# A change to a kernel

A Trainium2 kernel in raw Bass. Each change is traced through the code before it is run; then its result is given, and at the end why.

## The inputs

From the reference program:

~~~python
D_MODEL = 1024
BATCH = 1
SEQ = 512
DEPTH = 2
N_AB_LAYERS = (DEPTH + 1) // 2
N_C_LAYERS = DEPTH // 2
M_HEADS = 4
M_QK_DIM = 64
M_V_DIM = 128
M_CHUNK = 64
GATE_SOFTCAP = 15.0
G_HEADS = 4
G_K_DIM = 128
G_V_DIM = 128
G_CHUNK = 64
SHORT_CONV = 4
C_HEADS = 8
C_K_DIM = D_MODEL // C_HEADS
C_V_DIM = D_MODEL // C_HEADS
C_CHUNK = 32
D_FF = 2816
FFN_CONV = 3
EPS = 1e-6
M_QK = M_HEADS * M_QK_DIM
M_V = M_HEADS * M_V_DIM
G_QK = G_HEADS * G_K_DIM
G_V = G_HEADS * G_V_DIM
AB_SPLITS = (M_QK, M_QK, M_V, M_V, M_HEADS, M_HEADS, G_QK, G_QK, G_V, G_V, G_HEADS, G_HEADS)
AB_SPLIT_IDX = tuple(int(s) for s in np.cumsum(AB_SPLITS)[:-1])
AB_IN = sum(AB_SPLITS)
AB_MIX = M_V + G_V
C_K_TOTAL = C_HEADS * C_K_DIM
C_MIX = C_HEADS * C_V_DIM
C_IN = 2 * C_K_TOTAL + 2 * C_MIX
DEPTH_2 = 1
CHUNK = 64
HEAD_DIM = 64
POOL_WINDOWS = (2, 4, 8, 16)
POOL_WIDTH = D_MODEL // 4
POOL_GROUP = POOL_WIDTH // len(POOL_WINDOWS)
DSA_WIDTH = 3 * D_MODEL // 8
FOX_WIDTH = 3 * D_MODEL // 8
def setup_inputs(seed=0):
    out = dict(first_inputs(seed))
    for name, value in second_inputs(seed + 1).items():
        if name != "x":
            out[name + "_2"] = value
    return out
def setup_inputs(seed=0):
    import zlib
    import numpy as np
    out = dict(_drawn_inputs(seed))
    spreads = {}
    factors = {'norm_g_2': 8.0, 'pool_scale_2': 4.994, 'fox_bf_2': 3.394, 'final_g_2': 2.8}
    for name, (base, spread) in spreads.items():
        noise = np.random.default_rng([zlib.crc32(name.encode()), seed]).standard_normal(out[name].shape)
        drawn = base * np.exp(spread * noise) if base else spread * noise
        out[name] = __import__('jax').numpy.asarray(drawn.astype(out[name].dtype))
    for name, factor in factors.items():
        out[name] = (out[name] * factor).astype(out[name].dtype)
    return out
~~~

## The kernel

This version passes the check below. Parts that the changes do not touch are left out, as marked.

~~~python
from contextlib import ExitStack
import numpy as np
import concourse.bass as bass
from concourse import mybir
from concourse.alu_op_type import AluOpType as ALU
F32 = mybir.dt.float32
F32R = mybir.dt.float32r
U32 = mybir.dt.uint32
ACT = mybir.ActivationFunctionType
AX = mybir.AxisListType.X
P = 128
T = 512
NT = T // P
D = 1024
KD = D // P
# ... lines 16 to 42 left out
    def link(self, ins):
        self.n += 1
        ins.then_inc(self.sem, 1)
        self.eng.wait_ge(self.sem, self.base + self.n)
# ... lines 47 to 49 left out
        before, per_step = self.enter
# ... lines 51 to 57 left out
class Core:
# ... lines 59 to 83 left out
    def sb(self, name, shape, dtype=F32):
        return self.stack.enter_context(self.nc.sbuf_tensor(name, shape, dtype))
# ... lines 86 to 90 left out
    def load_ahead(self, sp, tiles, first=0, upto=0):
# ... lines 92 to 96 left out
    def first_loads(self, sp, tiles, first=0):
# ... lines 98 to 130 left out
    def project(self, out, j, ready=None, first=0, last=KD):
        for m in range(first, last):
            if ready:
                ready(m)
            s = slice(m * P, (m + 1) * P)
            ins = self.product(out, [x[:, s] for x in self.ws[j]], [x[:, m, :] for x in (self.uh, self.ul)], m == 0, m == KD - 1)
        return ins
# ... lines 138 to 158 left out
class Opening:
# ... lines 160 to 207 left out
    def project(self, pe, groups, ones=None):
        k = self.k
        for ms, js in groups:
            for m in ms:
                if m <= self.extra:
                    parts = 1 + self.extra if m == 0 else 1
                    w = T // parts
                    for i in range(parts):
                        pe.wait_ge(self.u_high, 1 + i if m == 0 else m + 1 + self.extra)
                        c = slice(w * i, w * i + w)
                        for j in js:
                            s = self.slots[j]
                            if m == 0:
                                self.wait_tile(pe, j)
                            for n in range(2):
                                k.nc.tensor.matmul(k.ps[s][:, c], k.ws[s][n][:, m * P:m * P + P], k.uh[:, m, c],
                                                   start=m == 0 and i == 0 and n == 0, stop=False)
                    pe.wait_ge(self.u_low, m + 1)
                    for j in js:
                        s = self.slots[j]
                        k.nc.tensor.matmul(k.ps[s][:, :], k.ws[s][0][:, m * P:m * P + P], k.ul[:, m, :], start=False, stop=False)
                    continue
                pe.wait_ge(self.u_low, m + 1)
                for j in js:
                    self.one(pe, j, m)
        for j in range(4):
            for m in (KD - 2, KD - 1):
                if j == 0:
                    pe.wait_ge(self.u_low, m + 1)
                ins = self.one(pe, j, m)
            ins.then_inc(k.proj_done, 1)
            if j == (0 if ones else 2) and not self.later:
                if ones:
                    pe.wait_ge(ones, 16)
                self.sum(pe)
# ... lines 243 to 249 left out
def load_inputs(k, gain, gate, ahead):
# ... lines 251 to 259 left out
    with nc.Block() as block:
# ... lines 261 to 283 left out
        def _(pe):
# ... lines 285 to 287 left out
            op.project(pe, [(range(4), (0, 1)), (range(4), (2, 3)), (range(4, KD - 2), range(4))], ones_loaded)
# ... lines 289 to 312 left out
        def _(dve):
# ... lines 314 to 334 left out
            ch2.link(nc.vector.tensor_tensor(t[:, 1:3, :], t[:, 1:3, :], t[:, 3:4, :].to_broadcast([P, 2, HC]), ALU.mult))
# ... lines 336 to 462 left out
def half_out(k, tag, half, gain_post, gain_next, reload=()):
# ... lines 464 to 466 left out
    moved, squared, gathered, summed, rooted, scaled, added, ln_done = (
        k.sem(f"{s}_{tag}") for s in ("moved", "squared", "gathered", "summed", "rooted", "scaled", "added", "ln_done"))
# ... lines 469 to 472 left out
    with nc.Block() as block:
# ... lines 474 to 484 left out
        def _(pe):
# ... lines 486 to 498 left out
            op.project(pe, [(range(KD - 2), range(4))])
        @block.scalar
        def _(act):
# ... lines 502 to 516 left out
            ch = Chain(act, ln_done)
# ... lines 518 to 567 left out
def half_last(k, half, gain):
# ... lines 569 to 571 left out
    added, squared, gathered, summed, rooted, ln_done, scaled, normed, stored = (k.sem(f"{s}_two") for s in (
        "added", "squared", "gathered", "summed", "rooted", "ln_done", "scaled", "normed", "stored"))
# ... lines 574 to 577 left out
    with nc.Block() as block:
# ... lines 579 to 598 left out
        def _(act):
# ... lines 600 to 608 left out
            Chain(act, ln_done).link(nc.scalar.activation(k.rstd[:, :], k.ps[0][:, :], ACT.Ln, bias=k.epsc[:, 0:1], scale=1.0 / D))
# ... lines 610 to 631 left out
def ffn(k, tag, layer, gain_next, ahead):
# ... lines 633 to 648 left out
    moved, squared, gathered, summed, rooted, scaled, added, ln_done = (
        sem(f"{s}_down{tag}") for s in ("moved", "squared", "gathered", "summed", "rooted", "scaled", "added", "ln_done"))
# ... lines 651 to 661 left out
    with nc.Block() as block:
# ... lines 663 to 684 left out
        def _(pe):
            k.go(first)
            def step(i, start):
                for s in range(4):
# ... lines 689 to 691 left out
                    elif s == 0:
                        k.project(bank(i, s)[:, :], s, None, 0, KD - 2)
                        opened.sum(pe)
                        k.project(bank(i, s)[:, :], s, None, KD - 2, KD).then_inc(k.proj_done, 1)
# ... lines 696 to 698 left out
                    k.project(bank(i, s)[:, :], s).then_inc(k.proj_done, 1)
# ... lines 700 to 714 left out
            op.project(pe, [(range(KD - 2), range(4))])
        @block.scalar
        def _(act):
# ... lines 718 to 768 left out
            ch = Chain(act, ln_done)
# ... lines 770 to 869 left out
def hgrn2(k, weights, half):
# ... lines 871 to 885 left out
    R = 4
# ... lines 887 to 899 left out
    def mask(name, lo):
        return k.c(name, lo, lo + P).rearrange("p (a l) -> p a l", a=1).to_broadcast([P, NT, P])
# ... lines 902 to 909 left out
    with nc.Block() as block:
# ... lines 911 to 924 left out
        def _(pe):
            early_products = [(j, m) for j in range(KD - 1) for m in range(4)]
            def project(h, lo, hi):
                for n in range(lo, hi):
                    s, m = n // KD, n % KD
                    if m == 0:
                        k.wait_split(pe, 4 * h + s)
                        if h > 1 or s:
                            pe.wait_ge((f_taken, q_taken, g_taken, v_ready)[s], h)
                    ins = k.project((b_o if h == 1 and s == 0 else k.ps[s])[:, :], s, None, m, m + 1)
                    if m == KD - 1:
                        ins.then_inc(k.proj_done, 1)
# ... lines 937 to 944 left out
            def fill(h, n):
                if h == 0:
                    project(1, slots_first[n], slots_first[n + 1])
                elif h < H - 1:
                    project(h + 1, slots_next[n], slots_next[n + 1])
# ... lines 950 to 962 left out
            def core(h):
                if h == 0:
                    project(1, 0, slots_first[0])
# ... lines 966 to 1160 left out
        def _(dve):
            ch = Chain(dve, ch_dve)
            def diff(h, l):
                b = LEVELS[l]
                g = G[:, :].rearrange("p (n b) -> p n b", b=2 * b)
                ref = g[:, :, b - 1:b].to_broadcast([P, T // (2 * b), 2 * b])
# ... lines 1167 to 1201 left out
            def decay_keys(h):
                if h:
                    dve.wait_ge(kd_ready, h)
                nc.vector.tensor_tensor(chunks(kdf), chunks(G), chunks(G)[:, :, P - 1:P].to_broadcast([P, NT, P]), ALU.subtract).then_inc(g_ready, 1)
# ... lines 1206 to 1291 left out
def mlstm(k, weights, ahead):
# ... lines 1293 to 1298 left out
    R = sb("gate_rows", [HA, 11, T], F32)
    A = sb("decay_rate", [HA, 1], F32)
    r_i, r_f, r_a, r_b, r_sp, r_F, r_Aa, r_M, r_e, r_abs, r_G = (R[:, i, :] for i in range(11))
    acc, vraw, on, bcm = (sb(f"m_{s}", [P, T], F32) for s in "acc v_raw on M".split())
    bcms = sb("m_M_next", [P, H - 1, T], F32)
    rows = nc.dram_tensor("row_scratch", (3 * HA, T), F32).ap()
# ... lines 1305 to 1334 left out
    with nc.Block() as block:
        @block.sync
        def _(sp):
            def spread_rows(out, kind, first, done):
                n = HA - first
                src = rows[kind * HA + first:(kind + 1) * HA, :].rearrange("(a h) t -> a h t", a=1).to_broadcast([P, n, T])
# ... lines 1341 to 1360 left out
        def _(pe):
            def project(h, s, lo=0, hi=KD):
                bank = b_qk(h) if s == 0 else k.ps[s]
                if lo == 0:
                    k.wait_split(pe, 3 * h + s)
                    if s == 0 and h == 1:
                        pe.wait_ge(raw_taken, 1)
                    elif s == 0:
                        pe.wait_ge(convolved, h - 1)
                    elif s == 3:
                        pe.wait_ge(convolved, H)
                    else:
                        pe.wait_ge(og_taken if s == 1 else v_ready, h)
                for m in range(lo, hi):
                    ins = k.product(bank[:, :], [x[:, m * P:(m + 1) * P] for x in k.ws[s]], [x[:, m, :] for x in (k.uh, k.ul)],
                                    m == 0, m == KD - 1)
                    if m == KD - 1:
                        ins.then_inc(k.proj_done, 1)
# ... lines 1379 to 1405 left out
            def body(h):
# ... lines 1407 to 1409 left out
                def fill(count):
                    for _ in range(min(count, len(units))):
                        g, s, m = units.pop(0)
                        project(g, s, m, m + 1)
# ... lines 1414 to 1448 left out
            project(1, 0)
            turn_v(0)
            project(1, 1)
# ... lines 1452 to 1454 left out
            project(1, 2)
# ... lines 1456 to 1459 left out
        def _(act):
# ... lines 1461 to 1535 left out
            ch.link(nc.scalar.activation(r_sp, r_f, ACT.Exp, scale=-CAP))
# ... lines 1537 to 1582 left out
        def _(dve):
# ... lines 1584 to 1675 left out
            ch.link(nc.vector.tensor_copy(r_f, raw[32:32 + HA, :]))
            nc.vector.tensor_scalar(r_f, r_f, gb(1), 1.0 / CAP, ALU.add, ALU.mult)
# ... lines 1678 to 1683 left out
            ch.link(nc.vector.tensor_tensor_scan(r_F, r_sp, r_sp, 0.0, ALU.add, ALU.max))
            ch.link(nc.vector.scalar_tensor_tensor(r_Aa, r_i, CAP, r_F, ALU.mult, ALU.add))
            ch.link(nc.vector.tensor_tensor_scan(r_M, r_Aa, r_Aa, 0.0, ALU.max, ALU.max))
            nc.vector.tensor_tensor(r_e, r_F, r_M, ALU.subtract).then_inc(m_rows, 1)
# ... lines 1688 to 1711 left out
def delta(k, weights, out_tiles):
# ... lines 1713 to 1748 left out
    def mask(name, lo=0, n=NT):
        return k.c(name, lo, lo + P).rearrange("p (a l) -> p a l", a=1).to_broadcast([P, n, P])
# ... lines 1751 to 1760 left out
    with nc.Block() as block:
# ... lines 1762 to 1779 left out
        def _(pe):
            def project(s, h, lo, hi):
                for m in range(lo, hi):
                    if m == 0:
                        k.wait_split(pe, seq[s, h])
                        if s == 3:
                            pe.wait_ge(gate_taken, h)
                        elif s == 2:
                            pe.wait_ge(kdb_ready, h + 1)
                        elif h == 1:
                            if s:
                                pe.wait_ge(qk_conv, 1)
                        else:
                            pe.wait_ge(at_ready if s else masked, h)
                    bank = qk1[s][0] if s < 2 and h == 1 else k.ps[s]
                    ins = k.product(bank[:, :], [x[:, m * P:(m + 1) * P] for x in k.ws[s]], [x[:, m, :] for x in (k.uh, k.ul)],
                                    m == 0, m == KD - 1)
                    if m == KD - 1:
                        ins.then_inc(k.proj_done, 1)
# ... lines 1799 to 1884 left out
            def body(h):
                n, f = h + 1, h + 2
                def fill(l, i):
# ... lines 1888 to 1890 left out
                    if n == 1 and l in (1, 2):
                        lo = 2 + 2 * l + i
                        project(3, n, lo, lo + 1)
                    if 1 < n < H and l <= 3:
                        lo = 2 * l + i
                        project(3, n, lo, lo + 1)
                    if l > 4:
                        lo = 2 * (2 * (l - 5) + i)
                        if f < H:
                            project(0, f, lo, lo + 2)
                def fill_chunk(c):
                    if f < H:
                        project(*((1, f) if c < 2 else (2, n)), 4 * (c % 2), 4 * (c % 2) + 4)
                    elif n < H:
                        project(2, n, 2 * c, 2 * c + 2)
# ... lines 1906 to 1938 left out
            project(0, 1, 0, KD)
            project(1, 1, 0, 4)
            norms(0)
            project(1, 1, 4, KD)
            keys(0)
            project(3, 1, 0, 4)
# ... lines 1945 to 2271 left out
                state(h, 1)
                if f < H:
                    take(f, 1)
                state(h, 2)
                if f < H:
                    convolve(f, 1)
                dve.wait_ge(o_done, h + 1)
                nc.vector.tensor_copy(on[:, :], b7[:, :]).then_inc(on_ready, 1)
            nc.vector.memset(epsp[:, :], EPS * P).then_inc(eps_set, 1)
            for i in range(2):
                take(0, i)
            convolve(0, 0)
            convolve(0, 1)
            take(1, 0)
            decays(0)
            take_gate(0)
            convolve(1, 0)
            unit(0)
            take(1, 1)
            convolve(1, 1)
            scores(0)
            for h in range(H):
                body(h)
            out(H - 1)
            out_tiles.low(dve, KD - 1)
    k.count({s: H for s in range(4)})
HI, DI = 8, 32
HF = 6
DH = 64
TOPK = 128
NEG = -3e38
OFF = [0, P, 3 * P, 6 * P, 10 * P]
@phase
def shared_inputs(k, weights, pool_w, ahead):
    nc = k.nc
    sem, sb = k.sem, k.sb
    rows = sb("s_rows", [HI, 4, T], F32)
    iq = sb("s_iq", [P, 2, T], F32)
    ik = sb("s_ik", [P, T], F32)
    ik_ready = sem("s_ik_ready")
    pv, pg, pp, pw = (sb("s_" + s, [P, 2, n], F32) for s, n in (("pv", T), ("pg", T), ("pp", T), ("pw", P)))
    s2 = sb("s_sum", [P, 2, T], F32)
    iw = sb("s_iw", [P, NT, HI], F32)
    sc = k.bias
    NW = 7
    k.opened()
    gate_taken, pg_taken = sem("s_gate_taken"), sem("s_pg_taken")
    forget_rows = nc.dram_tensor("forget_scratch", (HF, T), F32).ap()
    forget_out, forget_in = sem("s_forget_out"), sem("s_forget_in")
    pair_taken, pair_gate = sem("s_pair_taken"), sem("s_pair_gate")
    (pw_loaded, pool_used, bank_free, rows_taken, ln_done, f_ready, turned, iw_ready, dots_done, relu_ready,
     relu_used, pool_ready, pool_done, ch_dve, ch_act, ch_pool) = (sem("s_" + s) for s in (
         "pw_loaded pool_used bank_free rows_taken ln_done f_ready turned iw_ready dots_done relu_ready "
         "relu_used pool_ready pool_done ch_dve ch_act ch_pool").split())
    def order(p):
        if p < NW:
            return p % 4, p, p - 4
        return p - NW, (NW + 1 + p - NW if p < NW + 3 else NW), (p - 3 if p < NW + 3 else 3)
    def slot(n):
        return n % 4 if n < NW + 4 else n - NW - 4
    def pooling(eng, ch, i):
        src, wins = pv[:, i, :], 2 + 2 * i
        have = src
        for n in range(wins):
            d, dst = 1 << n, s2[:, n % 2, :]
            eng.tensor_copy(dst[:, 0:d], have[:, 0:d])
            ch.link(eng.tensor_tensor(dst[:, d:], have[:, d:], have[:, 0:T - d], ALU.add))
            have = dst
        rc = k.c("rcount", i * T, (i + 1) * T)
        for half in range(2):
            r = slice(64 * half, 64 * half + 64)
            ins = eng.tensor_tensor(pp[r, i, :], s2[r, half, :], rc[r], ALU.mult)
        ch.link(ins)
        eng.tensor_tensor(pp[:, i, :], pp[:, i, :], src, ALU.subtract).then_inc(pool_ready, 1)
    items = [(t, h) for t in range(1, NT) for h in range(HI)]
    r_f, r_n, r_F, r_w = (rows[:, i, :] for i in range(4))
    with nc.Block() as block:
        @block.sync
        def _(sp):
            sp.dma_start(pw[:, :, :], pool_w).then_inc(pw_loaded, 16)
# ... lines 2352 to 2362 stand in the diff
            def project(lo, hi):
                for n, m in (divmod(i, KD) for i in range(lo, hi)):
                    s, split, free = order(n)
                    if m == 0:
                        k.wait_split(pe, split)
                        pe.wait_ge(*((bank_free, free) if free else (gate_taken, 1)))
                    ins = k.project(k.ps[s][:, :], s, first=m, last=m + 1)
                    if m == KD - 1:
                        ins.then_inc(k.proj_done, 1)
            project(4 * KD, 5 * KD)
            pe.wait_ge(iw_ready, 1)
            for t in range(NT):
                ins = nc.tensor.transpose(k.ps[7][:, t * HI:(t + 1) * HI], r_w[:, t * P:(t + 1) * P], k.c("ident", 0, HI)[0:HI, :])
            ins.then_inc(turned, 1)
            pe.wait_ge(ik_ready, 2)
            pe.wait_ge(bank_free, 2)
            for n, (t, h) in enumerate(items):
                if n == 3:
                    pe.wait_ge(iw_ready, 2)
                if n >= 4:
                    pe.wait_ge(relu_used, n - 3)
                r = slice(DI * (h % 4), DI * (h % 4) + DI)
                nc.tensor.matmul(k.ps[4 + n % 4][:, 0:(t + 1) * P], iq[r, h // 4, t * P:(t + 1) * P], ik[r, 0:(t + 1) * P],
# ... lines 2386 to 2398 stand in the diff
            def high(n):
                if n >= 4:
                    k.wait_product(act, n - 4)
                k.split_high(act, slot(n), n // 4 if n < NW + 4 else 3)
            nc.scalar.preload_act_table_set(LNEXP)
            act.wait_ge(rows_taken, 1)
            ch.link(nc.scalar.activation(r_n[0:HF], r_n[0:HF], ACT.Exp, scale=-1.0))
            nc.scalar.activation(r_n[0:HF], r_n[0:HF], ACT.Ln, bias=1.0).then_inc(ln_done, 1)
            high(6)
            high(7)
            for n, (t, h) in enumerate(items):
                act.wait_ge(dots_done, n + 1)
                dots = k.ps[4 + n % 4][:, 0:(t + 1) * P]
                nc.scalar.activation(dots, dots, ACT.Relu).then_inc(relu_ready, 1)
                if n in (2, 11, 19):
                    high(NW + 1 + (2, 11, 19).index(n))
            for i in range(2):
                act.wait_ge(bank_free, 5 + i)
                nc.scalar.activation(pg[:, i, :], pg[:, i, :], ACT.Silu).then_inc(pg_taken, 1)
            high(NW + 4)
            high(NW + 5)
            act.wait_ge(pair_taken, 3)
            nc.scalar.activation(k.gate0[:, :], k.g_raw[:, :], ACT.Silu).then_inc(pair_gate, 1)
            nc.scalar.preload_act_table_set(LNEXP)
        @block.gpsimd
        def _(pool):
            for n in range(6, NW + 6):
                k.split_low(pool, slot(n), n, other=n == 6)
                if n == 8:
                    pool.wait_ge(bank_free, 3)
                    pooling(nc.gpsimd, Chain(pool, ch_pool), 0)
        @block.vector
        def _(dve):
            ch = Chain(dve, ch_dve)
            def take(n, out, done=bank_free):
                k.wait_product(dve, n)
                nc.vector.tensor_tensor(out, k.ps[order(n)[0]][:, :], k.rn[:, :], ALU.mult).then_inc(done, 1)
            take(0, ik[:, :], gate_taken)
            dve.wait_ge(gate_taken, 1)
            nc.vector.tensor_scalar(r_f[0:HF], ik[0:HF, :], k.p("foxb", 0)[0:HF], None, ALU.add)
            nc.vector.tensor_scalar(r_w, ik[32:32 + HI, :], HI ** -0.5, None, ALU.mult).then_inc(iw_ready, 1)
            dve.wait_ge(iw_ready, 1)
            ch.link(nc.vector.scalar_tensor_tensor(r_n[0:HF], r_f[0:HF], -1.0, r_f[0:HF], ALU.mult, ALU.max))
            nc.vector.tensor_scalar(r_f[0:HF], r_f[0:HF], -1.0, 0.0, ALU.mult, ALU.max).then_inc(rows_taken, 1)
            dve.wait_ge(rows_taken, 1)
            for a, b in ((0, 64), (32, 96)):
                nc.vector.tensor_copy(ik[a:a + DI, :], ik[b:b + DI, :]).then_inc(ik_ready, 1)
            for i in range(2):
                take(1 + i, iq[:, i, :])
            dve.wait_ge(turned, 1)
            nc.vector.tensor_copy(iw[:, :, :], k.ps[7][:, 0:NT * HI].rearrange("p (t h) -> p t h", h=HI)).then_inc(iw_ready, 1)
            dve.wait_ge(iw_ready, 2)
            for n, (t, h) in enumerate(items):
                dve.wait_ge(relu_ready, n + 1)
                s, r, w = sc[:, OFF[t]:OFF[t + 1]], k.ps[4 + n % 4][:, 0:(t + 1) * P], iw[:, t, h:h + 1]
                if h == 0:
                    nc.vector.tensor_scalar(s, r, w, None, ALU.mult).then_inc(relu_used, 1)
                else:
                    dve.wait_ge(relu_used, n)
                    nc.vector.scalar_tensor_tensor(s, r, w, s, ALU.mult, ALU.add).then_inc(relu_used, 1)
# ... lines 2459 to 2472 stand in the diff
            for n, out in enumerate((k.q0, k.k0, k.g_raw)):
                take(NW + n, out[:, :], pair_taken)
            for i in range(2):
                dve.wait_ge(pool_done, i + 1)
                dve.wait_ge(pg_taken, i + 1)
                nc.vector.scalar_tensor_tensor(k.y[:, i, :], k.ps[6 + i][:, :], k.p("pscale", i), pg[:, i, :], ALU.mult, ALU.mult).then_inc(pool_used, 1)
            dve.wait_ge(forget_in, 16)
    k.count({0: 2, 1: 2, 2: 2, 3: 1}, split=4)
class Choice:
    def __init__(self, k, done):
        self.k, self.done, self.n = k, done, 0
        self.m8 = k.sb("choice_max8", [P, NT, 8], F32)
        self.steps = [(kind, t) for r in range(TOPK // 8) for kind in range(2) for t in range(1, NT)]
    def some(self, dve, n):
        nc = self.k.nc
        for kind, t in self.steps[self.n:self.n + n]:
            s, m = self.k.bias[:, OFF[t]:OFF[t + 1]], self.m8[:, t, :]
            if self.n >= NT - 1:
                dve.wait_ge(self.done, self.n - NT + 2)
            ins = nc.vector.match_replace(s, m, s, NEG) if kind else nc.vector.max(m, s)
            ins.then_inc(self.done, 1)
            self.n += 1
    def finish(self, dve):
        nc, bias = self.k.nc, self.k.bias
        self.some(dve, len(self.steps))
        dve.wait_ge(self.done, self.n)
        nc.vector.tensor_copy(bias[:, 0:P], self.k.c("chunkdiag")).then_inc(self.done, 1)
        nc.vector.tensor_scalar(bias[:, P:OFF[4]], bias[:, P:OFF[4]], NEG / 2, -BIG, ALU.is_gt, ALU.mult).then_inc(self.done, 1)
        dve.wait_ge(self.done, self.n + 2)
@phase
def attention(k, fox_weights, dsa_weights, half):
    nc = k.nc
    sem, sb = k.sem, k.sb
    NF, NI = HF // 2, 2 * NT
    NP = 2 * NF
    R = 4
    items = [(a, t) for t in reversed(range(NT)) for a in range(2)]
    qs, ks, gates = ([first, sb(f"a_{s}1", [P, T], F32)] for first, s in ((k.q0, "q"), (k.k0, "k"), (k.gate0, "gate")))
    vraw = sb("a_v_raw", [P, T], F32)
    vp = k.sq
    pads_zeroed = sem("a_pads_zeroed")
    graw = k.g_raw
    L = sb("a_logits", [P, R, T], F32)
    PT = sb("a_probsT", [P, 2, T], F32)
    st = sb("a_stats", [P, NI, 4], F32)
    taken = [sem(f"a_{s}_taken") for s in ("q", "k", "g", "v")]
    (v_turned, v_copied, gate_done, st_done, logits_ready, max_ready, exp_done, inverted, p_ready, turned, pt_ready, pv_done, y_ready, masked) = (
        sem(f"a_{s}") for s in (
            "v_turned v_copied gate_done st_done logits_ready max_ready exp_done inverted p_ready turned pt_ready pv_done y_ready masked").split())
    choice = Choice(k, sem("choice_done"))
    b_s, b_t, b_o = k.ps[4:6], k.ps[6], k.ps[7]
    def weights(i, s):
        return fox_weights[4 * i + s, :, :] if i < NF else dsa_weights[4 * (i - NF) + s, :, :]
    def y_tile(i):
        return k.y[:, 5 + i if i < NF else 2 + i - NF, :]
    def by_keys(x):
        return x.rearrange("p (c l) -> p c l", l=P)
    def padded(a):
        return by_keys(vp[:, a, :])
    with nc.Block() as block:
        @block.sync
        def _(sp):
            more = k.first_loads(sp, [weights(0, s) for s in range(4)])
            for s in range(more, 4):
                k.wait_split(sp, (s + 1) % 4)
                k.load(sp, s, weights(1, s))
            for i in range(2, NP):
                for s in range(4):
                    k.wait_split(sp, 4 * i - 4 + s)
                    k.load(sp, s, weights(i, s))
            for s in range(4):
                k.wait_split(sp, 4 * NP - 4 + s)
                half.load(sp, s)
            for s in range(4):
                half.wait_tile(sp, s)
                half.load(sp, 4 + s)
        @block.tensor
        def _(pe):
            def project(i, lo, hi):
                for n in range(lo, hi):
                    s, m = divmod(n, KD)
                    if m == 0:
                        k.wait_split(pe, 4 * i + s)
                        if s == 3:
                            pe.wait_ge(v_copied, i)
                        elif i > 1:
                            pe.wait_ge(taken[s], i - 1)
                    ins = k.project(k.ps[s][:, :], s, first=m, last=m + 1)
                    if m == KD - 1:
                        ins.then_inc(k.proj_done, 1)
# ... lines 2563 to 2600 left out
            def body(i):
                nxt = i < NP - 1
                if nxt:
                    project(i + 1, 0, 8)
# ... lines 2605 to 2609 left out
                for n in range(NI):
                    if nxt:
                        project(i + 1, 8 + 3 * n, 11 + 3 * n)
# ... lines 2613 to 2713 left out
        def _(dve):
# ... lines 2715 to 2730 left out
            def body(i):
# ... lines 2732 to 2735 left out
                for n, (a, t) in enumerate(items):
# ... lines 2737 to 2745 left out
                    b = k.fb[:, 2 * i + a, 0:w] if fox else k.bias[:, OFF[t]:OFF[t + 1]]
# ... lines 2747 to 2771 left out
def program(nc, a):
# ... lines 2773 to 2793 left out
    with ExitStack() as s:
        k.fb = s.enter_context(nc.sbuf_tensor("forget_bc", [P, HF, T], F32))
# ... lines 2796 to 2799 left out
        half = Halves(k, "two", a["out2"], ORDER2, HF, own=own)
# ... lines 2801 to 2853 left out
    cut = lambda lo, n: w[:, lo:lo + n]
# ... lines 2855 to 2894 left out
~~~

## The check

Each version is built for the chip and then run in the instruction-level simulator with its race detector on. The run must end, and the outputs must be finite and agree with the reference within bounds. A version can fail by a data race, a semaphore race, a deadlock, NaN or inf, wrong values, a read of memory that it has not written, or a refusal by the build. The simulator fills memory that was never written with NaN and refuses most reads of bytes that still belong to an earlier tile.

## Change 1, to the kernel above

~~~diff
--- before.py
+++ after.py
@@ -2352,11 +2352,10 @@
             for n, tile in enumerate(ahead):
                 k.wait_split(sp, 4 + n if n < 3 else NW - 2 + n)
                 k.load(sp, n % 3, tile)
-                if n == 2:
-                    sp.wait_ge(f_ready, 1)
-                    sp.dma_start(forget_rows, r_F[0:HF, :]).then_inc(forget_out, 16)
-                    sp.wait_ge(forget_out, 16)
-                    sp.dma_start(k.fb[:, :, :], forget_rows.rearrange("(a h) t -> a h t", a=1).to_broadcast([P, HF, T])).then_inc(forget_in, 16)
+            sp.wait_ge(f_ready, 1)
+            sp.dma_start(forget_rows, r_F[0:HF, :]).then_inc(forget_out, 16)
+            sp.wait_ge(forget_out, 16)
+            sp.dma_start(k.fb[:, :, :], forget_rows.rearrange("(a h) t -> a h t", a=1).to_broadcast([P, HF, T])).then_inc(forget_in, 16)
             k.ahead = len(ahead) + 1
         @block.tensor
         def _(pe):
@@ -2386,13 +2385,12 @@
                                  start=True, stop=True, tile_position=(DI * (h % 4), 0)).then_inc(dots_done, 1)
                 if n % 4 == 3:
                     project(5 * KD + n - 3, 5 * KD + n + 1)
-            project((NW + 1) * KD, (NW + 3) * KD)
+            project((NW + 1) * KD, (NW + 4) * KD)
             pe.wait_ge(pw_loaded, 16)
             pe.wait_ge(pool_ready, 2)
             pe.wait_ge(relu_used, len(items))
             for i in range(2):
                 nc.tensor.matmul(k.ps[6 + i][:, :], pw[:, i, :], pp[:, i, :], start=True, stop=True).then_inc(pool_done, 1)
-            project((NW + 3) * KD, (NW + 4) * KD)
         @block.scalar
         def _(act):
             ch = Chain(act, ch_act)
@@ -2459,14 +2457,13 @@
                 if h == HI - 1:
                     dve.wait_ge(relu_used, n + 1)
                     ch.link(nc.vector.tensor_tensor(s[:, t * P:], s[:, t * P:], k.c("chunkdiag"), ALU.add))
-                if n == 5:
-                    dve.wait_ge(ln_done, 1)
-                    ch.link(nc.vector.tensor_tensor(r_f[0:HF], r_f[0:HF], r_n[0:HF], ALU.add))
-                    nc.vector.tensor_tensor_scan(r_F[0:HF], r_f[0:HF], r_f[0:HF], 0.0, ALU.add, ALU.max).then_inc(f_ready, 1)
                 if n in (3, 11, 19):
                     i = (3, 11, 19).index(n)
                     take(3 + i, (pv[:, 0, :], pv[:, 1, :], pg[:, 0, :])[i])
             take(6, pg[:, 1, :])
+            dve.wait_ge(ln_done, 1)
+            ch.link(nc.vector.tensor_tensor(r_f[0:HF], r_f[0:HF], r_n[0:HF], ALU.add))
+            nc.vector.tensor_tensor_scan(r_F[0:HF], r_f[0:HF], r_f[0:HF], 0.0, ALU.add, ALU.max).then_inc(f_ready, 1)
             dve.wait_ge(bank_free, 4)
             dve.wait_ge(pool_ready, 1)
             pooling(nc.vector, ch, 1)
~~~

### Trace

1. The diff, hunk by hunk.
   - Sync: the two forget DMAs (`r_F` to `forget_rows`, then `forget_rows` to `k.fb`) move from the n == 2 trip of the `ahead` loop to after the loop. Semaphores: `f_ready`, `forget_out`, `forget_in`.
   - PE: product 10 (`(NW + 3) * KD` to `(NW + 4) * KD`, bank `k.ps[3]`) moves ahead of the `pw_loaded`, `pool_ready` and `relu_used` waits and of the two pool matmuls into `k.ps[6]` and `k.ps[7]`.
   - DVE: the `ln_done` wait, the linked add into `r_f` and the scan into `r_F` move from trip n == 5 of the items loop to after `take(6, ...)`.

2. Numbers for the products. NW = 7 and KD = 8. `order(p)` gives (bank, split, free): p=4 (0,4,0), p=5 (1,5,1), p=6 (2,6,2), p=7 (0,8,4), p=8 (1,9,5), p=9 (2,10,6), p=10 (3,7,3). `items` has 3 × 8 = 24 entries. In the PE loop, n=3 and 7 run product 5, n=11 and 15 run product 6, n=19 and 23 run product 7. The new call runs products 8, 9 and 10, so every product still runs once and in ascending order.

3. Can product 10 overwrite a bank still being read? It writes `k.ps[3]`, previously filled by product 3. `take(3 + i, ...)` at DVE n=3 reads that bank. `bank_free` gets 1 and 2 from the `iq` takes, and 3 from `take(3)`. Product 10 starts with `pe.wait_ge(bank_free, 3)`. Only default `take` calls increment `bank_free`, all on DVE, so value 3 means the read of `k.ps[3]` has completed. Besides, product 9 has already waited for 6.

4. Is its weight split in place? It needs split 7. ACT issues `high(7)` before the items loop, and Pool's loop issues `split_low` for 7 as its second trip. No reload of slot 3 is printed: sync loads `n % 3`, that is slots 0 to 2, and `slot(11)`, `slot(12)` are 0 and 1. The weight for product 10 therefore stays put at either position.

5. Does an earlier product 10 disturb waits on `proj_done`? The increments stay in product order 7, 8, 9, 10. DVE's `take(NW + n)` needs 7 to 9, `high(11)` needs 7 and `high(12)` needs 8. The body of `wait_product` is left out, but no product's place in the sequence changed. The result in `k.ps[3]` is not read in this phase; `k.ps[6]` and `k.ps[7]` are different banks, so nothing there meets it.

6. Could PE now block where it formerly did not? Before the pool matmuls PE needs splits 8, 9, 10 and 7, and `bank_free` up to 6. Value 6 comes from `take(6, pg[:, 1, :])`, which needs product 6, finished at PE n=15. Splits 8, 9, 10 come from ACT `high` at n=2, 11, 19, needing products 4, 5 and 6: finished before the loop, after n=7, and after n=15. Pool pauses after split 8 for `bank_free` 3, given at DVE n=3. Nothing in this chain needs `pool_done`, so products 8 to 10 complete and PE reaches the pool waits.

7. Does `pool_ready` 2 still arrive? Pool gives the first after `bank_free` 3. DVE gives the second after `take(6)`, the moved block, `bank_free` 4 and `pool_ready` 1. The moved block's only wait on another engine is `ln_done`. That is signalled by ACT's Ln, issued before `high(6)` and needing only `rows_taken`, which DVE raises before the items loop. The path to the second increment contains no PE wait on itself.

8. Sync. Its trips wait for splits 4, 5, 6, then 8, 9, ... (`NW - 2 + n` with n=3 is 8). The old n == 2 trip blocked later loads on `f_ready`; now they go out without it. The length of `ahead` is not printed. None of these waits depends on `forget_in`. Splits 11 and 12 need trips 3 and 4, which now precede the forget DMAs, so they come no later. After the loop `sp.wait_ge(f_ready, 1)` is met by the DVE scan, which lies before every DVE wait on `pool_done`. DVE's final `dve.wait_ge(forget_in, 16)` comes after the scan. No cycle appears: scan, sync's two DMAs, final DVE wait.

9. Are the DMAs still ordered? The first reads `r_F` only after `f_ready`, attached to the scan that writes it. The second reads DRAM only after `sp.wait_ge(forget_out, 16)`. The Trainium skill's DMA page states that only the full 16 means all data landed and that the same queue does not order a DMA that reads what an earlier DMA wrote; here each semaphore has one DMA and the full wait. Loads queued in front cannot falsify either wait, since the forget semaphores are named only here. `k.fb` is held by `program` and is read in `attention`, after DVE has waited `forget_in` 16.

10. Do `r_f` and `r_n` survive until the later read? `rows` slices 0 to 3 are `r_f`, `r_n`, `r_F`, `r_w`. After `rows_taken`, ACT writes only `r_n[0:HF]`, finished at `ln_done`. PE reads only `r_w`. Between n == 5 and the new place DVE writes `sc`, `pv` and `pg`. The values are the same, and every row read was written: `r_f[0:HF]` by the `ALU.max` tensor_scalar behind `rows_taken`, `r_n` by Ln.

11. Same-engine hazards in the moved block. The VectorE page says the DRAIN does not make a read after a write safe without a wait. The add goes through `ch.link`, which increments and waits, so the scan reads a finished `r_f`. `take(6)` before it writes `pg[:, 1, :]`, disjoint. After the scan come two waits and `pooling`, touching `pv`, `s2`, `pp`; `r_F` is not read there. Both tensor inputs of the add and the scan start at partition 0, so the quadrants match.

12. Did the removed n == 5 block order anything else? Its link waits for its own add, and the accumulations do not rely on it. The accumulation at n=6 has its own `dve.wait_ge(relu_used, n)`, and the n=7 diagonal add waits `relu_used` 8. `ch` is a counter advanced in issue order by one engine; links still follow that order, whichever place the add takes. PE, ACT and Pool never wait on `ch_dve` in the printed lines.

13. PSUM at the pool matmuls: `pe.wait_ge(relu_used, len(items))` still guards banks 6 and 7 against the last DVE reads, and ACT's Relu on those banks precedes each such read through `relu_ready`. Product 10 touches neither. DVE's reads of banks 0, 1, 2 in `take(7..9)` may overlap PE writing bank 3, 6 or 7, which are other banks.

14. Weighing: no fault was found in order, data or progress. The riskiest accesses are the later DMA of `r_F` and the earlier write of `k.ps[3]`; `sp.wait_ge(f_ready, 1)` closes the first, `bank_free` with free = 3 the second. What remains open is the hidden body of the load and split helpers. The forecast is that the version passes.

Verdict before the run: it passes the check (chance of passing: 95 in 100).

### Result

The version passed the check. It also gave the right result on a Trainium2 chip.

## Why change 1 passed

A near version deadlocked:

~~~text
DeadlockException: Deadlock detected!
simulate(): machine quiescent with 34 timeline(s) still parked — deadlock:
  core 0 I-10559: parked on SemWait { wait: SyncWait { sync_type: semaphore, id: 134, ant_name: Some("s_f_ready"), wait_mode: sem_ge_imm, wait_value: Some(1), wait_reg: None }, receive_overhead_ns: 0 }
  core 0 I-10703: parked on SemWait { wait: SyncWait { sync_type: semaphore, id: 139, ant_name: Some("s_relu_used"), wait_mode: sem_ge_imm, wait_value: Some(13), wait_reg: None }, receive_overhead_ns: 29 }
[cut]
~~~

From that version to this one:

~~~diff
--- before.py
+++ after.py
@@ -2353,8 +2353,8 @@
                 k.wait_split(sp, 4 + n if n < 3 else NW - 2 + n)
                 k.load(sp, n % 3, tile)
-                sp.wait_ge(f_ready, 1)
-                sp.dma_start(forget_rows, r_F[0:HF, :]).then_inc(forget_out, 16)
-                sp.wait_ge(forget_out, 16)
-                sp.dma_start(k.fb[:, :, :], forget_rows.rearrange("(a h) t -> a h t", a=1).to_broadcast([P, HF, T])).then_inc(forget_in, 16)
+            sp.wait_ge(f_ready, 1)
+            sp.dma_start(forget_rows, r_F[0:HF, :]).then_inc(forget_out, 16)
+            sp.wait_ge(forget_out, 16)
+            sp.dma_start(k.fb[:, :, :], forget_rows.rearrange("(a h) t -> a h t", a=1).to_broadcast([P, HF, T])).then_inc(forget_in, 16)
             k.ahead = len(ahead) + 1
         @block.tensor
~~~

The riskiest point is where sync waits for the scan. The DVE scan now follows all 24 items and `take(6, pg[:, 1, :])`, so every weight load that those items need must be issued before `sp.wait_ge(f_ready, 1)`. The dedent puts that wait after the `ahead` loop.

The near version ran the wait in each trip. Trip 0 loaded slot 0, then sync parked on `s_f_ready` at 1. Slot 1 was not reloaded, so `high(9)`, called on ACT after the Relu of n=11, very likely could not finish; the helper bodies are not printed. `relu_ready` then stops at 12 and DVE stops after n=11 with `relu_used` at 12. PE at n=16 runs `pe.wait_ge(relu_used, n - 3)`, a wait for 13, which matches the message's `s_relu_used`, 13. With no further item, the scan never signals `f_ready`: a cycle.

In this version, trips 1 and 2 load slots 1 and 2 for splits 9 and 10 without needing the scan. The items finish, the scan runs, and sync then stores and reloads the rows. The rule comes from the code's waits and the message: a queue must not wait for a result that depends on loads standing behind that wait.

The trace in hindsight. The forecast was right. Step 8 decided it: loads go out without `f_ready`, and "No cycle appears: scan, sync's two DMAs, final DVE wait." Step 6 supplied the needed counts: splits 8, 9, 10 at n=2, 11, 19 after products 4, 5, 6, which recount correctly. It did not state that the loop's reloads of slots 1 and 2 feed splits 9 and 10 before the scan, the exact link that broke the near version. Steps 5 and 8 rested partly on left-out bodies: `wait_product`, `wait_split`, `load` and the length of `ahead`. The pass settles those doubts for this build, and the correct chip result agrees.

To carry over. When a producer moves later on one engine, check every queue that waits for it: loads that the producer's own predecessors need must be issued before that wait, including in each trip of a loop.
